# A change to a kernel

A Trainium2 kernel in raw Bass. Each change is traced through the code before it is run; then its result is given, and at the end why.

## The inputs

From the reference program:

~~~python
D_MODEL = 1024
BATCH = 1
SEQ = 256
DEPTH = 2
N_META = 16
DEEPNORM_ALPHA = (2 * DEPTH) ** 0.25
DEEPNORM_BETA = (8 * DEPTH) ** -0.25
LN_EPS = 1e-5
RG_WIDTH = 1344
RG_BLOCKS = 8
RG_BLOCK_W = RG_WIDTH // RG_BLOCKS
RG_CONV_W = 4
RG_C = 8.0
GLA_HEADS = 4
GLA_DK = D_MODEL // 2 // GLA_HEADS
GLA_DV = D_MODEL // GLA_HEADS
GLA_QK = GLA_HEADS * GLA_DK
GLA_VD = GLA_HEADS * GLA_DV
GLA_RANK = 16
GLA_TAU = 16.0
GLA_CHUNK = 64
GLA_PAD = (-N_META) % GLA_CHUNK
D_FF = 3584
N_EXPERTS = 8
TOP_K = 2
N_REC = (DEPTH + 1) // 2
N_GLA = DEPTH // 2
DEPTH_2 = 1
CHUNK = 64
Q_BLOCK = 128
EPS = 1e-6
MLA_HEADS = 8
MLA_NOPE = 64
MLA_ROPE = 32
MLA_QK = MLA_NOPE + MLA_ROPE
MLA_V = 64
MLA_Q_LORA = 384
MLA_KV_LORA = 256
ROPE_THETA = 10000.0
DIFF_HEADS = 4
DIFF_HEAD_DIM = 64
DIFF_V = 2 * DIFF_HEAD_DIM
REL_BUCKETS = 32
REL_MAX_DIST = 128
MIX_WIDTH = MLA_HEADS * MLA_V + DIFF_HEADS * DIFF_V
IN_WIDTH = sum(IN_WIDTHS)
IN_SPLITS = np.cumsum(IN_WIDTHS)[:-1].tolist()
N_GROUPS = 4
def setup_inputs(seed=0):
    out = dict(first_inputs(seed))
    for name, value in second_inputs(seed + 1).items():
        if name != "x":
            out[name + "_2"] = value
    return out
def setup_inputs(seed=0):
    import zlib
    import numpy as np
    out = dict(_drawn_inputs(seed))
    spreads = {}
    factors = {'rg_b_gates': 8.0,
     'gla_b_gate': 3.771,
     'gla_norm_g': 8.0,
     'b_ada_2': 2.726,
     'norm1_g_2': 6.603,
     'mla_cq_g_2': 8.0,
     'mla_ckv_g_2': 8.0,
     'mla_q_g_2': 8.0,
     'mla_k_g_2': 8.0,
     'diff_q_g_2': 8.0,
     'diff_k_g_2': 8.0,
     'lambda_q1_2': 8.0,
     'lambda_k1_2': 7.549,
     'lambda_q2_2': 8.0,
     'lambda_k2_2': 5.703,
     'diff_subln_g_2': 4.345,
     'norm2_g_2': 2.77,
     'b_rg_2': 7.099,
     'b_re_2': 8.0}
    for name, (base, spread) in spreads.items():
        noise = np.random.default_rng([zlib.crc32(name.encode()), seed]).standard_normal(out[name].shape)
        drawn = base * np.exp(spread * noise) if base else spread * noise
        out[name] = __import__('jax').numpy.asarray(drawn.astype(out[name].dtype))
    for name, factor in factors.items():
        out[name] = (out[name] * factor).astype(out[name].dtype)
    return out
~~~

## The kernel

This version passes the check below. Parts that the changes do not touch are left out, as marked.

~~~python
from contextlib import ExitStack
import math
import numpy as np
import concourse.bass as bass
from concourse import mybir
F32 = mybir.dt.float32
F32R = mybir.dt.float32r
I32 = mybir.dt.int32
U32 = mybir.dt.uint32
ALU = mybir.AluOpType
ACT = mybir.ActivationFunctionType
AX = mybir.AxisListType
# ... lines 13 to 15 left out
T = 272
CW = 2048
NRAW, NSPL = 4, 3
# ... lines 19 to 27 left out
TILES = [(2, 16, 0), (0, 128, 16), (1, 128, 144)]
XTILES = [(0, 128, 16), (1, 128, 144)]
QTILES = [(0, 128, 0), (1, 128, 128)]
C_ID, C_CM, C_SM, C_AM, C_IF, C_UP, C_IO, C_END = 0, 128, 256, 528, 912, 928, 1056, 1312
# ... lines 32 to 49 left out
    def up(self, *keys, by=1):
        self.n += by
        for key in keys:
            self.value[key] = self.n
        return by
    def label(self, key):
        self.value[key] = self.n
    def at(self, *key):
        return 1 if Sig.counting else self.value[key]
# ... lines 59 to 64 left out
    def take(self, e, *key):
        while self.back[self.turn] is None:
            self.turn = (self.turn + 1) % 8
        i = self.turn
        self.turn = (i + 1) % 8
        for sig, *mark in self.back[i]:
            e.wait_ge(sig.s, sig.at(*mark))
        self.back[i] = None
        assert not Sig.counting or key not in self.of, key
        self.of[key] = i
        return self.ps[i]
    def give(self, key, *backs):
        self.back[self.of[key]] = backs
# ... lines 78 to 89 left out
    def __init__(self, raw, hi, lo, pe, name=""):
        self.raw, self.hi, self.lo, self.pe, self.name = raw, hi, lo, pe, name
        self.chunks, self.split, self.index, self.stop, self.kept = [], [], {}, None, set()
    def add(self, key, rows, n, pieces, split=True, zero=False, keep=False):
        i = len(self.chunks)
        if keep:
            self.kept.add(i)
        if split:
            self.split.append(i)
        self.index[key] = i
        self.chunks.append((key, rows, n, pieces, len(self.split) - 1 if split else None, zero))
# ... lines 101 to 103 left out
def build(nc, d, out):
    ctx = ExitStack()
    sem = lambda name: ctx.enter_context(nc.semaphore(name))
    sb = lambda name, shape, dt=F32: ctx.enter_context(nc.sbuf_tensor(name, shape, dt))
    pe, act, dve, pool = (Sig(sem(f"s_{n}_done")) for n in ("pe", "act", "dve", "pool"))
    bank = Banks([ctx.enter_context(nc.psum_tensor(f"ps{i}", [128, 512], F32)) for i in range(8)])
# ... lines 110 to 112 left out
    M = Stream([Sig(sem(f"s_raw{i}_in")) for i in range(NRAW)], Sig(sem("s_hi")), Sig(sem("s_lo")), pe)
    cst = sb("cst", [128, C_END])
    with ExitStack() as own:
        right = lambda name, shape, dt=F32: own.enter_context(nc.sbuf_tensor(name, shape, dt, side="right"))
        xh = right("xh", [128, 8, T], F32R)
        xl = right("xl", [128, 8, T], F32R)
        raw = right("raw", [128, NRAW, CW])
# ... lines 120 to 123 left out
    right = lambda name, shape, dt=F32: ctx.enter_context(nc.sbuf_tensor(name, shape, dt, side="right"))
# ... lines 125 to 146 left out
    def by_rows(w, o, m, n):
        return lambda s: [(s.rearrange("p (k n) -> p k n", k=m), w[:, o:o + n].rearrange("(k p) n -> p k n", p=128))]
    def by_blocks(w, j, p):
        return lambda s: [(s.rearrange("p (i n) -> p i n", i=2), w[2 * p * j:2 * p * j + 2 * p, :].rearrange("(i p) n -> p i n", p=p))]
    w_rg, w_ro, w_gl, w_i2 = d["rg_w_in"][0], d["rg_w_out"][0], d["gla_w_in"][0], d["w_in_2"][0]
# ... lines 152 to 165 left out
    for j in range(6):
        M.add(("xr", j), 128, 8 * 224, by_rows(w_rg, 1344 + 224 * j, 8, 224))
    for j in range(4):
        M.add(("gt", j), 112, 2 * 3 * 336, gate_pieces(j), zero=True)
    for j in range(6):
        M.add(("gb", j), 128, 8 * 224, by_rows(w_rg, 224 * j, 8, 224))
    plan_ada(2)
    for j in range(6):
        M.add(("ro", j), 112, CW, by_blocks(w_ro, j, 112), keep=True)
    for j in range(14):
        M.add(("ffn", "g", j), 128, CW, by_rows(d["ffn_w_in"][0], 256 * j, 8, 256))
        M.add(("ffn", "u", j), 128, CW, by_rows(d["ffn_w_in"][0], 3584 + 256 * j, 8, 256))
        plan_ada(2 if j == 0 else 1 if j in FFN_ADA else 0)
# ... lines 179 to 194 stand in the diff
    def moe_order(ne, F):
        if F > 512:
            return [(x, e_) for e_ in range(ne) for x in "ud"]
        return [("u", 0)] + [y for e_ in range(ne) for y in [("u", e_ + 1)] * (e_ + 1 < ne) + [("d", e_)]]
    def plan_first(S, key):
        w_in, w_out = d["moe_w_in"][0], d["moe_w_out"][0]
        def chunk(x, u, nm, gi, j):
            if nm == "d":
                part = lambda v: w_out[bass.ds(v, 1), 256 * j:256 * j + 256, :].rearrange("e (p k) n -> p (e k) n", p=128)
                m = 2
            else:
                o, n = GROUPS[gi]
                o, m = o + (3584 if nm == "u" else 0), 1
                part = lambda v: w_in[bass.ds(v, 1), 128 * j:128 * j + 128, o:o + n].rearrange("e (k p) n -> p (e k) n", p=128)
            w = CW if nm == "d" else n
            pieces = lambda s, v: [(s[:, 0:w].rearrange("p (k n) -> p k n", k=m), part(v))]
            S.add((key, x, nm, gi, j, u), 128, w, pieces, split=False)
        for x in range(NP1):
            steps = [(nm, gi, j) for gi in range(len(GROUPS)) for nm in "gu" for j in range(8)]
# ... lines 214 to 255 left out
    main.pe, main.act, main.dve, main.S, main.bank = pe, act, dve, R1, bank
    second = Main()
    second.pe, second.act, second.dve, second.S, second.bank = pe, act, dve, R2, bank
    ROUNDS1, ROUNDS2 = ("m1b", "m1c", "m1d"), ("m2b", "m2c", "m2d")
    again1, again2 = Again("m1", NRING1, plan_first, ROUNDS1), Again("m2", NRING, plan_pairs, ROUNDS2)
    at = [0]
# ... lines 262 to 266 left out
    def ph(name, shape, dt=F32):
        return phase_ctx[0].enter_context(nc.sbuf_tensor(f"{name}_{at[0]}", shape, dt))
# ... lines 269 to 277 left out
    I = ph("I", [112, 12, T])
# ... lines 279 to 284 left out
    bgr = ph("bgr", [4, 128])
    ngb = ph("ngb", [128, 1024])
    bgT = ph("bgT", [128, 4])
    zT = ph("zT", [16, T])
# ... lines 289 to 294 left out
    kot = ph("kot", [128, 3, 512])
    vt = ph("vt", [128, 3, 1024])
    rt = ph("rt", [128, 2, 1024])
# ... lines 298 to 303 stand in the diff
    bias = sb("bias", [128, 4, 384])
    pf = sb("pf", [128, 2])
    w1 = dict(hh=ph("hh", [128, 2, 1024]), ahm=ph("ahm", [128, 28, 128]),
# ... lines 307 to 316 left out
    more1 = ph("more1", [128, NMORE1, CW])
# ... lines 318 to 362 left out
    def mm3(e, o, lh, ll, rh, rl, start, stop):
        e.matmul(o, lh, rh, start=start, stop=False)
        e.matmul(o, lh, rl, start=False, stop=False)
        return e.matmul(o, ll, rh, start=False, stop=stop)
    def weights(e, S, key):
        i = S.index[key]
        _, rows, n, _, s, _ = S.chunks[i]
        if s is None:
            e.wait_ge(S.raw[i % NRAW].s, S.raw[i % NRAW].at(i))
            return raw[0:rows, i % NRAW, 0:n]
        e.wait_ge(S.lo.s, S.lo.at(s))
        return whi[0:rows, s % NSPL, 0:n], wlo[0:rows, s % NSPL, 0:n]
    def used(S, key):
        return ("used", S.index[key])
    def split_hi(e, S, s):
        if s >= (len(S.split) if S.stop is None else S.stop):
            return
        i = S.split[s]
        _, rows, n, _, _, _ = S.chunks[i]
        e.wait_ge(S.raw[i % NRAW].s, S.raw[i % NRAW].at(i))
        if s >= NSPL:
            e.wait_ge(S.pe.s, S.pe.at("used", S.split[s - NSPL]))
        e.activation(whi[0:rows, s % NSPL, 0:n], raw[0:rows, i % NRAW, 0:n], ACT.Copy).then_inc(S.hi.s, S.hi.up((s,)))
    def split_half(e, S, s, half):
# ... lines 387 to 389 left out
        ins = e.tensor_tensor(wlo[:, s % NSPL, a], raw[:, i % NRAW, a], whi[:, s % NSPL, a].bitcast(F32), ALU.subtract)
        if half:
            ins.then_inc(S.lo.s, S.lo.up((s,)))
        else:
            ins.then_inc(dve.s, dve.up())
    def split_lo(e, S, s):
        if s >= (len(S.split) if S.stop is None else S.stop):
            return
        i = S.split[s]
        _, rows, n, _, _, _ = S.chunks[i]
        e.wait_ge(S.hi.s, S.hi.at(s))
        e.tensor_tensor(wlo[0:rows, s % NSPL, 0:n], raw[0:rows, i % NRAW, 0:n], whi[0:rows, s % NSPL, 0:n].bitcast(F32),
                        ALU.subtract).then_inc(S.lo.s, S.lo.up((s,)))
    def load_chunks(e, S, begin, end):
        for i in range(begin, end):
# ... lines 405 to 408 left out
            if i >= NRAW:
                p = S.chunks[i - NRAW][4]
                if p is None or i - NRAW in S.kept:
                    e.wait_ge(S.pe.s, S.pe.at("used", i - NRAW))
                else:
                    e.wait_ge(S.lo.s, S.lo.at(p))
# ... lines 415 to 417 left out
            for dst, src in pieces(slot):
                e.dma_start(dst, src).then_inc(S.raw[k].s, S.raw[k].up((i,), by=16))
# ... lines 420 to 426 left out
    def act_turn(e, key, tiles, nk, hi, gain=None, begin=0):
        c0, c1 = min(c for _, _, c in tiles), max(c + n for _, n, c in tiles)
        for k in range(begin, nk):
            p, o = bank(key, k)[:, c0:c1], hi[:, k, c0:c1]
            e.wait_ge(pe.s, pe.at(key, "T", k))
            if gain is not None and gain(k) is not None:
                e.activation(o, p, ACT.Copy, scale=gain(k)).then_inc(act.s, act.up((key, "hi", k)))
            else:
                e.activation(o, p, ACT.Copy).then_inc(act.s, act.up((key, "hi", k)))
    def dve_turn(e, key, tiles, nk, hi, lo, gain=None, begin=0):
        c0, c1 = min(c for _, _, c in tiles), max(c + n for _, n, c in tiles)
        for k in range(begin, nk):
            p, oh, ol = bank(key, k)[:, c0:c1], hi[:, k, c0:c1], lo[:, k, c0:c1]
            e.wait_ge(act.s, act.at(key, "hi", k))
            if gain is not None and gain(k) is not None:
                e.scalar_tensor_tensor(ol, p, gain(k), oh.bitcast(F32), ALU.mult, ALU.subtract).then_inc(dve.s, dve.up((key, "lo", k)))
            else:
                e.tensor_tensor(ol, p, oh.bitcast(F32), ALU.subtract).then_inc(dve.s, dve.up((key, "lo", k)))
    NTMP = 4
    def act_shift_turn(e, key, tiles, hi, gain, shift, tmp):
        c0, c1 = min(c for _, _, c in tiles), max(c + n for _, n, c in tiles)
        for k in (1, 3, 5, 7):
            x = tmp[:, k % NTMP, 0:c1 - c0]
            e.wait_ge(pe.s, pe.at(key, "T", k))
            if k >= NTMP:
                e.wait_ge(dve.s, dve.at(key, "lo", k - NTMP))
            e.activation(x, bank(key, k)[:, c0:c1], ACT.Identity, bias=shift(k), scale=gain(k)).then_inc(act.s, act.up((key, "x", k)))
            for j in (k - 1, k):
                sig = act if j % 2 else dve
                e.wait_ge(sig.s, sig.at(key, "x", j))
                e.activation(hi[:, j, c0:c1], tmp[:, j % NTMP, 0:c1 - c0], ACT.Copy).then_inc(act.s, act.up((key, "hi", j)))
    def dve_shift_turn(e, key, tiles, hi, lo, gain, shift, tmp):
        c0, c1 = min(c for _, _, c in tiles), max(c + n for _, n, c in tiles)
        def whole(k):
            e.wait_ge(pe.s, pe.at(key, "T", k))
            if k >= NTMP:
                e.wait_ge(dve.s, dve.at(key, "lo", k - NTMP))
            e.tensor_scalar(tmp[:, k % NTMP, 0:c1 - c0], bank(key, k)[:, c0:c1], gain(k), shift(k), ALU.mult, ALU.add).then_inc(
                dve.s, dve.up((key, "x", k)))
        def low(k):
            e.wait_ge(act.s, act.at(key, "hi", k))
            e.tensor_tensor(lo[:, k, c0:c1], tmp[:, k % NTMP, 0:c1 - c0], hi[:, k, c0:c1].bitcast(F32), ALU.subtract).then_inc(
# ... lines 469 to 489 left out
        for key in keys:
# ... lines 491 to 494 left out
    def pe_ada(e, j):
# ... lines 496 to 504 left out
        ins.then_inc(pe.s, pe.up(("ada", g), used(M, ("ada", j))))
        if r == 3:
            bank.give(("ada", g), (act, "ada_row", g))
    def act_ada(e, g):
# ... lines 509 to 511 left out
        e.activation(ada_row[g % 2], bank("ada", g)[:, 0:256], ACT.Copy).then_inc(act.s, act.up(("ada_row", g)))
# ... lines 513 to 533 left out
    def pe_last_two(e, key, acc, front, wkeys, x, meta, tiles=XTILES):
# ... lines 535 to 540 left out
        for t, n, cc in tiles:
            for m in range(4):
                wh, wl = w[m // 2]
# ... lines 544 to 546 left out
            ins.then_inc(pe.s, pe.up((key, "tile", t), *(used(M, k) for k in wkeys)))
# ... lines 548 to 554 left out
        for i, tiles in enumerate(groups):
# ... lines 556 to 602 left out
    def pe_turn_tiles(e, key, norm, tiles, nk, ahead, back=None):
# ... lines 604 to 644 left out
    def sp_setup(e):
        e.dma_start(cst[:, 0:C_CM], d["consts"][:, 0:C_CM]).then_inc(landed["ident"].s, landed["ident"].up(("all",), by=16))
# ... lines 647 to 649 left out
    def pool_setup(e):
# ... lines 651 to 665 left out
        e.dma_start(cst[:, C_CM:], d["consts"][:, C_CM:]).then_inc(landed["cst"].s, landed["cst"].up(("all",), by=16))
        for j in range(4):
            i = M.index["gt", j]
            p = M.chunks[i - NRAW][4]
            if p is None:
                e.wait_ge(pe.s, pe.at("used", i - NRAW))
            else:
                e.wait_ge(M.lo.s, M.lo.at(p))
# ... lines 674 to 678 left out
    def pe_spin_apart(e, key, n, width=512):
# ... lines 680 to 699 left out
    def act_setup(e):
        act_turn(e, "x0", TILES, 5, xh)
        e.wait_ge(M.raw[0].s, M.raw[0].at(0))
        for key, a in XR0:
# ... lines 704 to 712 left out
        e.activation(silp[:, :, 0:1], silc.unsqueeze(2), ACT.Silu).then_inc(act.s, act.up(("silc",)))
    def dve_setup(e):
# ... lines 715 to 717 left out
        for key, a in XR0:
            e.wait_ge(M.hi.s, M.hi.at(*key))
            e.tensor_tensor(wlo[:, 0, a], raw[:, 0, a], whi[:, 0, a].bitcast(F32), ALU.subtract).then_inc(M.lo.s, M.lo.up(key))
# ... lines 721 to 730 left out
    def pe_rg_in(e, key, back):
        for j in range(6):
            if (key, j) == ("xr", 0):
                e.wait_ge(M.lo.s, M.lo.at("first"))
                wh, wl = (a[:, 0, 0:1792].rearrange("p (k n) -> p k n", k=8) for a in (whi, wlo))
            else:
                wh, wl = (w.rearrange("p (k n) -> p k n", k=8) for w in weights(e, M, (key, j)))
            for i in range(2):
                m = 2 * j + i
                p = bank.take(e, key, m)[0:112, 0:T]
                for k in range(8):
                    if key == "xr" and m == 0:
                        if k == 4:
                            e.wait_ge(M.lo.s, M.lo.at(0))
                        e.wait_ge(dve.s, dve.at("x0", "lo", k))
                    ins = mm3(e, p, wh[:, k, 112 * i:112 * i + 112], wl[:, k, 112 * i:112 * i + 112], xh[:, k, :], xl[:, k, :],
                              k == 0, k == 7)
                ins.then_inc(pe.s, pe.up((key, m), used(M, (key, j))) if i else pe.up((key, m)))
# ... lines 749 to 751 left out
    def pe_rg(e):
        pe_rg_in(e, "xr", "conv")
        for j in range(4):
            wh, wl = (w.rearrange("p (g k n) -> p g k n", g=2, k=3) for w in weights(e, M, ("gt", j)))
            e.wait_ge(dve.s, dve.at("xc", 3 * j + 2))
            for mt in range(3):
                for g in range(2):
# ... lines 759 to 763 left out
                    ins.then_inc(pe.s, pe.up(("gt", 3 * j + mt, g), used(M, ("gt", j))))
# ... lines 765 to 770 left out
        for j in range(4):
            wh, wl = (w.rearrange("p (i n) -> p i n", i=2) for w in weights(e, M, ("ro", j)))
# ... lines 773 to 780 left out
            ins.then_inc(pe.s, pe.up(used(M, ("ro", j))))
# ... lines 782 to 787 left out
    def act_rg(e):
        s = NSPL
        def behind(m):
            e.wait_ge(dve.s, dve.at("conv", m))
            e.activation(xch[:, m, :], X2[:, m, :], ACT.Copy).then_inc(act.s, act.up(("xc", m)))
        for m in range(12):
# ... lines 794 to 800 left out
            e.activation(X1[:, m, 3:275], p, ACT.Copy).then_inc(act.s, act.up())
# ... lines 802 to 834 left out
        def high(j):
            for m in range(3 * j, 3 * j + 3):
                e.wait_ge(dve.s, dve.at("ym", m))
                e.activation(xch[:, m, :], I[:, m, :], ACT.Copy).then_inc(act.s, act.up(("yh", m)))
# ... lines 839 to 972 left out
    def pe_ffn(e):
        e.wait_ge(landed["cst"].s, landed["cst"].at("all"))
        for j in range(14):
            for nm in "gu":
                wh, wl = (w.rearrange("p (k n) -> p k n", k=8) for w in weights(e, M, ("ffn", nm, j)))
                for i in range(2):
                    p = bank.take(e, "f" + nm, 2 * j + i)[:, 0:T]
                    for k in range(8):
                        if j == 0 and nm == "g" and i == 0:
                            e.wait_ge(dve.s, dve.at("x1", "lo", k))
                        ins = mm3(e, p, wh[:, k, 128 * i:128 * i + 128], wl[:, k, 128 * i:128 * i + 128], xh[:, k, :], xl[:, k, :],
                                  k == 0, k == 7)
                    ins.then_inc(pe.s, pe.up(("f" + nm, 2 * j + i), used(M, ("ffn", nm, j))) if i else pe.up(("f" + nm, 2 * j)))
# ... lines 986 to 997 left out
        for j in range(12):
            wh, wl = (w.rearrange("p (i n) -> p i n", i=2) for w in weights(e, M, ("ffn", "d", j)))
# ... lines 1000 to 1007 left out
            ins.then_inc(pe.s, pe.up(used(M, ("ffn", "d", j))))
# ... lines 1009 to 1012 left out
        pe_turn_tiles(e, "x2", "ln1", TILES, 8, 6)
        pe.label(("end_ffn",))
    def act_ffn(e, s):
        e.wait_ge(pe.s, pe.at("end_rg"))
        e.wait_ge(dve.s, dve.at("end_rg"))
        for j in range(14):
# ... lines 1019 to 1021 left out
            for f in (2 * j, 2 * j + 1):
# ... lines 1023 to 1026 left out
                e.activation(g, bank("fg", f)[:, 0:T], ACT.Silu).then_inc(act.s, act.up(("fg", f)))
                e.wait_ge(dve.s, dve.at("fu", f))
                e.activation(fah[:, f, :], g, ACT.Copy).then_inc(act.s, act.up(("fa", f)))
# ... lines 1030 to 1039 left out
    def dve_ffn(e, s):
# ... lines 1041 to 1059 left out
        for j in range(13):
            split_lo(e, M, s)
            s += 1
        dve_ln_tiles(e, "ln1", (TILES[:2], TILES[2:]))
        split_lo(e, M, s)
        s += 1
        dve_shift_turn(e, "x2", TILES, xh, xl, ln_gain(8), ln_shift(8), ln_tmp)
# ... lines 1067 to 1070 left out
    on = vt
    def pool_gla(e):
        e.wait_ge(pe.s, pe.at("ln1", "tile", 1))
        e.dma_start(bgr[:, :], d["gla_b_gate"][0].rearrange("(a n) -> a n", a=4)).then_inc(landed["bgr"].s, landed["bgr"].up(("all",), by=16))
        e.dma_start(ngb[:, :], d["gla_norm_g"][0].rearrange("(a h) n -> a (h n)", a=1).partition_broadcast(128)).then_inc(
            landed["ngb"].s, landed["ngb"].up(("all",), by=16))
        e.wait_ge(pe.s, pe.at("end_ffn"))
        e.dma_start(wgu, d["gla_w_gate_up"][0]).then_inc(landed["wgu"].s, landed["wgu"].up(("all",), by=16))
# ... lines 1079 to 1084 stand in the diff
            m = 2 * j + i
            p = bank.take(e, key, m)[:, 0:T]
            for k in range(8):
                ins = mm3(e, p, wh[:, k, 128 * i:128 * i + 128], wl[:, k, 128 * i:128 * i + 128], xh[:, k, :], xl[:, k, :], k == 0, k == 7)
            ins.then_inc(pe.s, pe.up((key, m), used(M, (key, j))) if i else pe.up((key, m)))
            bank.give((key, m), (dve, key, m))
    def pe_tokm(e, key, j, tiles, n, tx=None):
        wh, wl = (w.rearrange("p (k n) -> p k n", k=8) for w in weights(e, M, (key, j)))
        for t, nt, cc in tiles:
            p = bank.take(e, key, j, t)[0:nt, 0:n]
            for k in range(8):
                if tx is not None and t == tiles[0][0]:
                    e.wait_ge(dve.s, dve.at(tx, "lo", k))
                ins = mm3(e, p, xh[:, k, cc:cc + nt], xl[:, k, cc:cc + nt], wh[:, k, :], wl[:, k, :], k == 0, k == 7)
            ins.then_inc(pe.s, pe.up((key, j, t), used(M, (key, j))))
            bank.give((key, j, t), (act, key, j, t))
    def pe_rows_out(e, key, acc, tiles, tx, chunks):
        for j in range(chunks):
            wh, wl = (w.rearrange("p (i n) -> p i n", i=2) for w in weights(e, M, (key, j)))
            for i in range(2):
                k = 2 * j + i
                e.wait_ge(dve.s, dve.at(tx, "lo", k))
                for t, n, cc in tiles:
                    for q in range(2):
# ... lines 1109 to 1135 stand in the diff
        pe_ada_columns(e, 2)
        pe_chan(e, "gq", 0)
        pe_chan(e, "gq", 1)
# ... lines 1139 to 1145 stand in the diff
            p = bank.take(e, "ko", t)
            for hh in range(4):
                ins = e.transpose(p[0:n, 128 * hh:128 * hh + 128], E4[:, hh, cc:cc + n], idn)
# ... lines 1149 to 1151 left out
        for t, n, cc in XTILES:
            p = bank.take(e, "sc", t)
            for hh in range(4):
                ins = e.matmul(p[:, 128 * hh:128 * hh + 128], E2[:, hh, cc:cc + 128], E1[:, hh, cc:cc + 128], start=True, stop=True)
# ... lines 1156 to 1166 stand in the diff
                p = bank.take(e, "kv", ch, pr)
                for hh in (2 * pr, 2 * pr + 1):
                    ins = e.matmul(p[:, 256 * (hh % 2):256 * (hh % 2) + 256], kot[p0:p0 + n, t, 128 * hh:128 * hh + 128],
                                   vt[p0:p0 + n, t, 256 * hh:256 * hh + 256], start=True, stop=True)
                ins.then_inc(pe.s, pe.up(("kv", ch, pr)))
                bank.give(("kv", ch, pr), (dve, "S", ch, pr))
        for t, n, cc in XTILES:
            e.wait_ge(dve.s, dve.at("S", 2 * t + 1, 1))
            for pr in range(2):
                p = bank.take(e, "o", t, pr)
                for hh in (2 * pr, 2 * pr + 1):
                    o = slice(256 * (hh % 2), 256 * (hh % 2) + 256)
                    e.matmul(p[:, o], sc[:, t, 128 * hh:128 * hh + 128], vt[:, t, 256 * hh:256 * hh + 256], start=True, stop=False)
# ... lines 1180 to 1184 left out
        pe_tokm(e, "gr", 3, XTILES, 256)
# ... lines 1186 to 1188 left out
        def turn(k, t):
            if t == 0:
                p[k] = bank.take(e, "x3", k)
            return e.transpose(p[k][:, XTILES[t][2]:XTILES[t][2] + 128], on[:, t, 128 * k:128 * k + 128], idn)
# ... lines 1193 to 1196 left out
        for k in range(8):
# ... lines 1198 to 1200 left out
            bank.give(("x3", k), (dve, "x3", "lo", k))
        acc = {(t, q): bank.take(e, "ln2", t, q) for t, _, _ in XTILES for q in range(2)}
        pe_rows_out(e, "go", acc, XTILES, "x3", 2)
        pe_ada(e, 18)
        pe_last_two(e, "ln2", acc, None, [("go", 2), ("go", 3)],
                    lambda m, cc, n: (xh[:, 4 + m, cc:cc + n], xl[:, 4 + m, cc:cc + n]), [])
        for j in range(19, 23):
            pe_ada(e, j)
        pe_ada_columns(e, 4)
# ... lines 1210 to 1220 stand in the diff
        e.activation(fl(E1), fl(E1), ACT.Ln, bias=1.0).then_inc(act.s, act.up(("ln1p",)))
        split_hi(e, M, s)
        s += 1
# ... lines 1224 to 1227 left out
        e.activation(fl(E1), fl(lg), ACT.Exp, scale=1.0 / 16).then_inc(act.s, act.up(("E1",)))
        e.activation(fl(E3), fl(bb), ACT.Exp, scale=1.0 / 16).then_inc(act.s, act.up(("E3",)))
        for j in range(4):
# ... lines 1231 to 1237 stand in the diff
                    e.activation(kot[0:n, t, :], bank("ko", t)[0:n, :], ACT.Copy).then_inc(act.s, act.up(("ko", t)))
                for t, n, _ in tiles:
                    if t == tiles[-1][0] and (key, j) != ("gr", 2):
                        split_hi(e, M, s)
                        s += 1
                    e.wait_ge(pe.s, pe.at(key, j, t))
                    e.activation(dst[0:n, t, 256 * j:256 * j + 256], bank(key, j, t)[0:n, 0:256], f).then_inc(act.s, act.up((key, j, t)))
        split_hi(e, M, s)
        s += 1
        for t, n, _ in XTILES:
            e.wait_ge(pe.s, pe.at("gr", 3, t))
            e.activation(rt[0:n, t, 768:1024], bank("gr", 3, t)[0:n, 0:256], ACT.Silu).then_inc(act.s, act.up(("gr", 3, t)))
        split_hi(e, M, s)
        s += 1
        act_turn(e, "x3", XTILES, 8, xh)
        split_hi(e, M, s)
        s += 1
        act_ln_tiles(e, "ln2", XTILES[:1], lambda: act_ada(e, 4))
        act_router_turn(e, "x4", ln_gain(16), ln_shift(16))
        act.label(("end_gla",))
        return s
# ... lines 1259 to 1275 stand in the diff
        for hh in range(4):
            e.tensor_tensor_scan(bb[:, hh, :], cst[:, C_SM:C_SM + T], lg[:, hh, :], 0.0, ALU.mult, ALU.add).then_inc(dve.s, dve.up())
        e.wait_ge(dve.s, dve.n)
# ... lines 1279 to 1289 left out
        split_lo(e, M, s)
        s += 1
        for j in range(2):
            for m in (2 * j, 2 * j + 1):
                p = bank("gk", m)[:, 0:T]
                e.wait_ge(pe.s, pe.at("gk", m))
# ... lines 1296 to 1298 left out
                e.tensor_tensor(E4[:, m, :], p, E4[:, m, :], ALU.mult).then_inc(dve.s, dve.up(("gk", m)))
        split_lo(e, M, s)
# ... lines 1301 to 1305 left out
        for j in range(2):
            for m in (2 * j, 2 * j + 1):
                p, f = bank("gq", m)[:, 0:T], 128.0 ** -0.5
                e.wait_ge(pe.s, pe.at("gq", m))
                e.scalar_tensor_tensor(E1[:, m, :], p, f, E1[:, m, :], ALU.mult, ALU.mult).then_inc(dve.s, dve.up())
                e.scalar_tensor_tensor(E3[:, m, :], p, f, E3[:, m, :], ALU.mult, ALU.mult).then_inc(dve.s, dve.up(("gq", m)))
            for _ in range(1 + j):
# ... lines 1313 to 1318 stand in the diff
            for hh in range(4):
                e.copy_predicated(sc[:, t, 128 * hh:128 * hh + 128], cst[:, C_CM:C_CM + 128].bitcast(U32),
                                  bank("sc", t)[:, 128 * hh:128 * hh + 128]).then_inc(dve.s, dve.up(("sc", t)))
        dve_ada(e, 3)
# ... lines 1323 to 1328 stand in the diff
                if ch and pr == 0:
                    e.wait_ge(dve.s, dve.n)
                for hh in (2 * pr, 2 * pr + 1):
                    o, a = Sst[:, ch, 256 * hh:256 * hh + 256], bank("kv", ch, pr)[:, 256 * (hh % 2):256 * (hh % 2) + 256]
                    if ch == 0:
                        e.tensor_copy(o, a).then_inc(dve.s, dve.up(("S", ch, pr)))
# ... lines 1335 to 1337 left out
        e.wait_ge(act.s, act.at("gr", 2, 1))
        e.wait_ge(landed["ngb"].s, landed["ngb"].at("all"))
        for t in range(2):
            e.tensor_tensor(rt[:, t, 0:768], rt[:, t, 0:768], ngb[:, 0:768], ALU.mult).then_inc(dve.s, dve.up())
        split_lo(e, M, s)
        s += 1
        for t in range(2):
            z = slice(4 * t, 4 * t + 4)
# ... lines 1346 to 1359 left out
            e.wait_ge(act.s, act.at("gr", 3, t))
            e.tensor_tensor(rt[:, t, 768:1024], rt[:, t, 768:1024], ngb[:, 768:1024], ALU.mult).then_inc(dve.s, dve.up())
            e.wait_ge(dve.s, dve.n)
            e.tensor_tensor(on[:, t, :], on[:, t, :], rt[:, t, :], ALU.mult).then_inc(dve.s, dve.up(("og", t)))
# ... lines 1364 to 1381 left out
        up = cst[:, C_UP:C_UP + 128]
        e.matmul(p[:, 0:ne], up, masks[:, 0, 0:ne], start=True, stop=True)
        e.matmul(p[:, 16:16 + ne], up, masks[:, 1, 0:ne], start=True, stop=False)
        ins = e.matmul(p[:, 16:16 + ne], one[:, :], masks[:, 0, 0:ne], start=False, stop=True)
# ... lines 1386 to 1412 left out
    def load_ring(e, C, slots, main):
        for i, (_, _, _, pieces, _, _) in enumerate(C.S.chunks):
# ... lines 1415 to 1420 left out
            for dst, src in pieces(slot):
                e.dma_start(dst, src).then_inc(C.S.raw[i % len(slots)].s, C.S.raw[i % len(slots)].up((i,), by=16))
    def load_first(e, C, main):
        place = {}
        for i, ((key, x, _, _, _, u), _, _, pieces, _, _) in enumerate(C.S.chunks):
# ... lines 1426 to 1436 left out
            for dst, src in pieces(slot, place[key, s]):
                e.dma_start(dst, src).then_inc(C.S.raw[i % NRING1].s, C.S.raw[i % NRING1].up((i,), by=16))
    def pair_weights(e, C, slots, key, m):
        both = []
        for u in range(2):
            i = C.S.index[(*key, u)]
            n = C.S.chunks[i][2]
            e.wait_ge(C.S.raw[i % len(slots)].s, C.S.raw[i % len(slots)].at(i))
# ... lines 1445 to 1450 left out
        key, rank, back, number, many = (srt[:, i, :] for i in range(5))
# ... lines 1452 to 1491 left out
    def pe_first(e, C, key, w, extra=None):
# ... lines 1493 to 1580 left out
        def up(x, before):
            for i in range(4):
                e.wait_ge(C.act.s, C.act.at(key, "part", x, i))
            a = xg1[:, x % 2]
            step = 0
            for gi, (o, n) in enumerate(GROUPS):
                for nm in "gu":
                    ps_, po = [], None
                    for j in range(8):
                        both = pair_weights(e, C, SLOTS1, (key, x, nm, gi, j), 1)
                        for what in ("mo", "om")[j % 2]:
                            if what == "o":
                                po = po or bk.take(e, key, nm + "o", x, gi)
                                for c in range(4):
                                    ins = e.matmul(po[32 * c:32 * c + 32, 0:n // 4], a[:, j, 128:160], quarter(both[0][:, 0, :], n, c),
                                                   start=j == 0, stop=j == 7)
                                continue
                            for b in range(n // 512):
                                if j == 0:
                                    ps_.append(bk.take(e, key, nm, x, gi, b))
                                for v in range(2):
                                    ins = e.matmul(ps_[b][64 * v:64 * v + 64, :], a[:, j, 64 * v:64 * v + 64],
                                                   both[v][:, 0, 512 * b:512 * b + 512], start=j == 0, stop=j == 7)
                        ins.then_inc(C.pe.s, C.pe.up(*pair_used(C, (key, x, nm, gi, j)), (key, nm, x, gi)))
                        step += 1
                        if step == 2 and before >= 0:
                            scatter(before)
                        if x + 1 < NP1 and step == 10:
                            choose_sel(x + 1)
                        if x + 1 < NP1 and 11 <= step < 15:
                            part(x + 1, step - 11)
                        if gi and nm == "g" and j == 0:
                            turn(x, gi - 1)
                        if extra is not None:
                            extra(e, x, step)
                    for b in range(n // 512):
                        bk.give((key, nm, x, gi, b), (C.act, key, "silu", x, gi, b) if nm == "g" else (C.dve, key, "mul", x, gi, b))
                    bk.give((key, nm + "o", x, gi), (C.act, key, "siluo", x, gi) if nm == "g" else (C.dve, key, "mulo", x, gi))
# ... lines 1619 to 1653 left out
    def act_first(e, C, key, w, extra=None):
        bk = C.bank
        def choose_sel(x):
# ... lines 1657 to 1660 left out
            e.activation(w["selT"][:, x % 2].rearrange("p t n -> p (t n)"), bk(key, "sel", x)[:, :], ACT.Copy).then_inc(
                C.act.s, C.act.up((key, "selT", x)))
            e.wait_ge(C.pe.s, C.pe.at(key, "sel", x))
            e.activation(w["gs"][:, x % 2, :], bk(key, "gs", x)[:, 0:2], ACT.Copy).then_inc(C.act.s, C.act.up((key, "gs", x)))
        def part(x, i):
            e.wait_ge(C.pe.s, C.pe.at(key, "part", x, i))
            e.activation(xg1[:, x % 2, 2 * i:2 * i + 2, :], bk(key, "part", x, i)[:, 0:320].rearrange("p (k n) -> p k n", k=2),
                         ACT.Copy).then_inc(C.act.s, C.act.up((key, "part", x, i)))
        def turn(x, gi):
# ... lines 1670 to 1673 left out
            for b in range(n // 512):
                e.wait_ge(C.pe.s, C.pe.at(key, "turn", x, gi, b))
                e.activation(w["ahm"][:, f + 4 * b:f + 4 * b + 4, :].rearrange("p k n -> p (k n)"), bk(key, "turn", x, gi, b)[:, :],
                             ACT.Copy).then_inc(C.act.s, C.act.up((key, "ah", x, gi, b)))
# ... lines 1678 to 1680 left out
            e.activation(v.rearrange("p (c i) n -> p i c n", i=4) if n == 2048 else v.rearrange("p (i c) n -> p i c n", c=4),
                         bk(key, "turno", x, gi)[:, 0:128 * m].rearrange("p (i c n) -> p i c n", i=m, c=4),
                         ACT.Copy).then_inc(C.act.s, C.act.up((key, "aho", x, gi)))
        def up(x):
            step = 0
            for gi, (o, n) in enumerate(GROUPS):
                for nm in "gu":
                    for j in range(8):
                        step += 1
                        if x + 1 < NP1 and step == 10:
                            choose_sel(x + 1)
                        if x + 1 < NP1 and 11 <= step < 15:
                            part(x + 1, step - 11)
                        if gi and nm == "g" and j == 0:
                            turn(x, gi - 1)
                        if extra is not None:
                            extra(e, x, step)
                    if nm == "g":
                        e.wait_ge(C.pe.s, C.pe.at(key, "g", x, gi))
                        for b in range(n // 512):
                            if gi or x:
                                y_, g_ = (x, gi - 1) if gi else (x - 1, 1)
                                e.wait_ge(C.pe.s, C.pe.at(key, "turno", y_, g_))
                            e.activation(w["sgm"][:, b, :], bk(key, "g", x, gi, b)[:, :], ACT.Silu).then_inc(
                                C.act.s, C.act.up((key, "silu", x, gi, b)))
                        e.activation(w["sgo"][:, 0:n // 4], bk(key, "go", x, gi)[:, 0:n // 4], ACT.Silu).then_inc(
                            C.act.s, C.act.up((key, "siluo", x, gi)))
# ... lines 1708 to 1724 left out
    def dve_first(e, C, key, w, r, extra=None, between=None):
# ... lines 1726 to 1747 left out
        def up(x):
            step = 0
            for gi, (o, n) in enumerate(GROUPS):
                for nm in "gu":
                    for j in range(8):
                        step += 1
                        if step == 2 and x:
                            gather_out(x - 1)
                        if extra is not None:
                            extra(e, x, step)
                e.wait_ge(C.pe.s, C.pe.at(key, "u", x, gi))
                for b in range(n // 512):
                    g = w["sgm"][:, b, :]
                    e.wait_ge(C.act.s, C.act.at(key, "silu", x, gi, b))
                    e.tensor_tensor(g, g, bk(key, "u", x, gi, b)[:, :], ALU.mult).then_inc(C.dve.s, C.dve.up((key, "mul", x, gi, b)))
                g = w["sgo"][:, 0:n // 4]
                e.wait_ge(C.act.s, C.act.at(key, "siluo", x, gi))
                e.tensor_tensor(g, g, bk(key, "uo", x, gi)[:, 0:n // 4], ALU.mult).then_inc(C.dve.s, C.dve.up((key, "mulo", x, gi)))
            choose(x + 2)
# ... lines 1767 to 1788 left out
        for r, key in enumerate(ROUNDS1):
# ... lines 1790 to 1809 left out
    def load_flag(engine, n, key, when=None):
# ... lines 1811 to 1832 left out
    def act_moe_copy(e, key, hh, src, ts=(0, 1)):
# ... lines 1834 to 1943 left out
        for nm in ("pos0", "pos1", "posr", "relb"):
            e.wait_ge(landed[nm].s, landed[nm].at("all"))
        e.tensor_copy(pf[:, :], pi[:, :]).then_inc(dve.s, dve.up(("pf",)))
        for dst, src in ((i2, pkb), (j2, pi)):
# ... lines 1948 to 1984 left out
    def pe_pairs(e, C, key, w, extra=None):
# ... lines 1986 to 2027 left out
        def up(x, before):
            e.wait_ge(C.act.s, C.act.at(key, "part", x, 1))
            u = 128 * (x % 2)
            step = 0
            for nm in "gu":
                p = bk.take(e, key, nm, x)
                for kh in range(2):
                    both = pair_weights(e, C, SLOTS, (key, x, nm, kh), 4)
                    for k in range(4):
                        kk_ = 4 * kh + k
                        for v in range(2):
                            ins = e.matmul(p[64 * v:64 * v + 64, :], xg[:, kk_, u + 64 * v:u + 64 * v + 64], both[v][:, k, :],
                                           start=kk_ == 0, stop=kk_ == 7)
                    ins.then_inc(C.pe.s, C.pe.up(*pair_used(C, (key, x, nm, kh)), (key, nm, x)))
                    step += 1
                    if step == 1 and x + 1 < NP:
                        choose_sel(x + 1)
                    if step == 2 and before >= 0:
                        scatter(before)
                    if step in (2, 3) and x + 1 < NP:
                        part(x + 1, step - 2)
                    if extra is not None:
                        extra(e, x, step)
                bk.give((key, nm, x), (C.act, key, "silu", x) if nm == "g" else (C.dve, key, "mul", x))
# ... lines 2052 to 2081 left out
    def act_pairs(e, C, key, w, extra=None):
# ... lines 2083 to 2105 left out
        def up(x):
            for step in range(1, 5):
                if step == 1 and x + 1 < NP:
                    choose_sel(x + 1)
                if step == 2:
                    e.wait_ge(C.pe.s, C.pe.at(key, "g", x))
                    if x >= 2:
                        e.wait_ge(C.pe.s, C.pe.at(key, "turn", x - 2))
                    e.activation(w["sg"][:, x % 2, :], bk(key, "g", x)[:, :], ACT.Silu).then_inc(C.act.s, C.act.up((key, "silu", x)))
                if step in (2, 3) and x + 1 < NP:
                    part(x + 1, step - 2)
                if extra is not None:
                    extra(e, x, step)
# ... lines 2119 to 2139 left out
    def dve_pairs(e, C, key, w, r, extra=None):
# ... lines 2141 to 2151 left out
        def up(x):
            for step in range(1, 5):
                if step == 4:
                    g = w["sg"][:, x % 2, :]
                    e.wait_ge(C.act.s, C.act.at(key, "silu", x))
                    e.wait_ge(C.pe.s, C.pe.at(key, "u", x))
                    e.tensor_tensor(g, g, bk(key, "u", x)[:, :], ALU.mult).then_inc(C.dve.s, C.dve.up((key, "mul", x)))
                if extra is not None:
                    extra(e, x, step)
            choose(x + 2)
# ... lines 2162 to 2191 left out
        for r, key in enumerate(ROUNDS2):
# ... lines 2193 to 2282 left out
    def act_tokm(e, key, j, tiles, s, dst, f=ACT.Copy):
# ... lines 2284 to 2459 left out
    def pe_mid(e):
# ... lines 2461 to 2473 left out
        for j in range(2):
            wh, wl = (w.rearrange("p (k n) -> p k n", k=3) for w in weights(e, M, ("uq", j)))
# ... lines 2476 to 2481 left out
        wh, wl = (w.rearrange("p (k n) -> p k n", k=2) for w in weights(e, M, ("ukv", 0)))
# ... lines 2483 to 2513 left out
        for j in range(2):
            wh, wl = (w.rearrange("p (i n) -> p i n", i=2) for w in weights(e, M, ("wo", j)))
# ... lines 2516 to 2908 left out
        M.stop = first_split
# ... lines 2910 to 2920 left out
        M.stop = len(M.split)
# ... lines 2922 to 2927 left out
        M.stop = first_split
# ... lines 2929 to 2939 left out
        M.stop = len(M.split)
# ... lines 2941 to 3010 left out
~~~

## The check

Each version is built for the chip and then run in the instruction-level simulator with its race detector on. The run must end, and the outputs must be finite and agree with the reference within bounds. A version can fail by a data race, a semaphore race, a deadlock, NaN or inf, wrong values, a read of memory that it has not written, or a refusal by the build. The simulator fills memory that was never written with NaN and refuses most reads of bytes that still belong to an earlier tile. The race detector takes semaphore waits and drains, with what follows from them, as order. Queue order serves between TensorE's matmuls and transposes, except in the row-tile case below; on another engine it does not order a compute instruction's write after an earlier compute instruction's read, whatever the distance. It also counts as data races, when nothing orders them, two engines on one PSUM bank and 32-partition quadrant, reads included; two matmuls from different row tiles of one tiling mode into one bank and quadrant; and two Pool instructions in which different Q7 cores both read or both write the same 16 partitions, the cores being counted from each operand's start partition. A wait on an engine's compute instruction covers its earlier compute instructions. Most reads of SBUF or PSUM bytes last written under another tensor's name are refused, padding included.

## Change 1, to the kernel above

~~~diff
--- before.py
+++ after.py
@@ -179,16 +179,17 @@
     plan_ada(2)
     for j in range(14):
         M.add(("ffn", "d", j), 128, CW, by_blocks(d["ffn_w_out"][0], j, 128), keep=True)
-    M.add(("gz", 0), 128, 128, by_rows(w_gl, 3072, 8, 16))
     for j in range(2):
         M.add(("gk", j), 128, CW, by_rows(w_gl, 512 + 256 * j, 8, 256))
+        if j == 0:
+            M.add(("gz", 0), 128, 128, by_rows(w_gl, 3072, 8, 16))
         plan_ada(2)
     for j in range(2):
         M.add(("gq", j), 128, CW, by_rows(w_gl, 256 * j, 8, 256))
     plan_ada(2)
     for nm, o in (("gv", 1024), ("gr", 2048)):
         for j in range(4):
-            M.add((nm, j), 128, CW, by_rows(w_gl, o + 256 * j, 8, 256))
+            M.add((nm, j), 128, CW, by_rows(w_gl, o + 256 * j, 8, 256), keep=nm == "gv")
     for j in range(4):
         M.add(("go", j), 128, CW, by_blocks(d["gla_w_out"][0], j, 128))
     plan_ada(8)
@@ -298,6 +299,7 @@
     Sst = ph("Sst", [128, 4, 1024])
     sc = ph("sc", [128, 2, 512])
     mv8 = ph("mv8", [128, 8, 2])
+    xm = ph("xm", [128, 8, 32])
     wgu = h[0:16, 2, 0:512]
     phase()
     early.close()
@@ -1079,6 +1081,17 @@
         for s in (act, dve):
             e.wait_ge(s.s, s.at("end_ffn"))
         pool_ln(e, 1)
+    def pe_first_blocks(e, key, chunk, tx, backs):
+        wh, wl = (w.rearrange("p (k n) -> p k n", k=8) for w in weights(e, M, chunk))
+        p = [bank.take(e, key, i)[:, 0:T] for i in range(2)]
+        for k in range(8):
+            e.wait_ge(dve.s, dve.at(tx, "lo", k))
+            for i in range(2):
+                ins = mm3(e, p[i], wh[:, k, 128 * i:128 * i + 128], wl[:, k, 128 * i:128 * i + 128], xh[:, k, :], xl[:, k, :],
+                          k == 0, k == 7)
+        ins.then_inc(pe.s, pe.up((key, 0), (key, 1), used(M, chunk)))
+        for i in range(2):
+            bank.give((key, i), backs[i])
     def pe_chan(e, key, j, first=None):
         wh, wl = (w.rearrange("p (k n) -> p k n", k=8) for w in weights(e, M, (key, j)))
         for i in range(2):
@@ -1109,27 +1122,44 @@
                         ins = mm3(e, acc[t, q][:, :], xh[:, k, cc:cc + n], xl[:, k, cc:cc + n],
                                   wh[:, i, 512 * q:512 * q + 512], wl[:, i, 512 * q:512 * q + 512], k == 0, k == 7)
             ins.then_inc(pe.s, pe.up((key,), used(M, (key, j))))
+    def pe_meta_values(e, j):
+        i = M.index["gv", j]
+        w = raw[:, i % NRAW, 0:CW].rearrange("p (k n) -> p k n", k=8)
+        o = slice(256 * (j % 2), 256 * (j % 2) + 256)
+        p = bank("gvm", j // 2) if j % 2 else bank.take(e, "gvm", j // 2)
+        if j == 0:
+            e.wait_ge(dve.s, dve.at("xm"))
+        for r in range(2):
+            for c in range(4):
+                ins = e.matmul(p[32 * c:32 * c + 32, o], xm[:, 4 * r + c, :], w[:, 4 * r + c, :], start=r == 0, stop=r == 1)
+        ins.then_inc(pe.s, pe.up(("gvm", j // 2), used(M, ("gv", j))))
+        if j % 2:
+            bank.give(("gvm", j // 2), (dve, "gvm", j // 2))
+    def dve_meta_values(e, b):
+        o = vt[0:16, 2, 512 * b:512 * b + 512]
+        e.wait_ge(pe.s, pe.at("gvm", b))
+        e.tensor_copy(o, bank("gvm", b)[0:16, :]).then_inc(dve.s, dve.up())
+        for c in range(1, 4):
+            e.wait_ge(dve.s, dve.n)
+            e.tensor_tensor(o, o, bank("gvm", b)[32 * c:32 * c + 16, :], ALU.add).then_inc(dve.s, dve.up(("gvm", b)))
     def pe_gla(e):
+        pe_first_blocks(e, "gk", ("gk", 0), "x2", [(dve, "gk", i) for i in range(2)])
         wh, wl = (w.rearrange("p (k n) -> p k n", k=8) for w in weights(e, M, ("gz", 0)))
         p = bank.take(e, "gz")[0:16, 0:T]
         for k in range(8):
-            e.wait_ge(dve.s, dve.at("x2", "lo", k))
             ins = mm3(e, p, wh[:, k, :], wl[:, k, :], xh[:, k, :], xl[:, k, :], k == 0, k == 7)
         ins.then_inc(pe.s, pe.up(("gz",), used(M, ("gz", 0))))
-        bank.give(("gz",), (act, "zT"))
         for j in (10, 11):
             pe_ada(e, j)
-        p = bank.take(e, "bg")
         e.wait_ge(landed["bgr"].s, landed["bgr"].at("all"))
-        e.transpose(p[:, 0:4], bgr[:, :], cst[0:4, C_ID:C_ID + 4]).then_inc(pe.s, pe.up(("bg",)))
-        bank.give(("bg",), (dve, "bgT"))
         e.wait_ge(act.s, act.at("zT"))
+        e.transpose(bank("gz")[:, 288:292], bgr[:, :], cst[0:4, C_ID:C_ID + 4]).then_inc(pe.s, pe.up(("bg",)))
+        bank.give(("gz",), (act, "zT"), (dve, "bgT"))
         e.wait_ge(landed["wgu"].s, landed["wgu"].at("all"))
         for hh in range(4):
             p = bank.take(e, "lg", hh)
             e.matmul(p[:, 0:T], wgu[:, 128 * hh:128 * hh + 128], zT[:, :], start=True, stop=True).then_inc(pe.s, pe.up(("lg", hh)))
             bank.give(("lg", hh), (dve, "lg", hh))
-        pe_chan(e, "gk", 0)
         pe_chan(e, "gk", 1)
         for j in (12, 13):
             pe_ada(e, j)
@@ -1139,7 +1169,8 @@
         for j in (14, 15):
             pe_ada(e, j)
         for j in range(2):
-            pe_tokm(e, "gv", j, TILES, 256)
+            pe_tokm(e, "gv", j, XTILES, 256)
+            pe_meta_values(e, j)
         pe_ada_columns(e, 3)
         e.wait_ge(dve.s, dve.at("gk", 3))
         for t, n, cc in TILES:
@@ -1156,11 +1187,13 @@
             ins.then_inc(pe.s, pe.up(("sc", t)))
             bank.give(("sc", t), (dve, "sc", t))
         for j in range(2, 4):
-            pe_tokm(e, "gv", j, TILES, 256)
+            pe_tokm(e, "gv", j, XTILES, 256)
+            pe_meta_values(e, j)
         for j in range(3):
             pe_tokm(e, "gr", j, XTILES, 256)
         e.wait_ge(act.s, act.at("gv", 3, 1))
         e.wait_ge(act.s, act.at("ko", 1))
+        e.wait_ge(dve.s, dve.at("gvm", 1))
         for ch in range(4):
             t, p0, n = ((2, 0, 16), (0, 0, 64), (0, 64, 64), (1, 0, 64))[ch]
             for pr in range(2):
@@ -1210,11 +1243,11 @@
         pe_turn_tiles(e, "x4", "ln2", QTILES, 8, 6, by_turns)
         pe.label(("end_gla",))
     def act_gla(e, s):
+        split_hi(e, M, s)
+        s += 1
         e.wait_ge(pe.s, pe.at("gz"))
         e.activation(zT[:, :], bank("gz")[0:16, 0:T], ACT.Copy).then_inc(act.s, act.up(("zT",)))
         act_ada(e, 2)
-        split_hi(e, M, s)
-        s += 1
         e.wait_ge(dve.s, dve.at("E1"))
         e.activation(fl(E1), fl(E1), ACT.Exp).then_inc(act.s, act.up())
         e.wait_ge(act.s, act.n)
@@ -1231,7 +1264,7 @@
             split_hi(e, M, s)
             s += 1
         act_ada(e, 3)
-        for key, tiles, dst, f in (("gv", TILES, vt, ACT.Copy), ("gr", XTILES, rt, ACT.Silu)):
+        for key, tiles, dst, f in (("gv", XTILES, vt, ACT.Copy), ("gr", XTILES, rt, ACT.Silu)):
             for j in range(4 if key == "gv" else 3):
                 for t, n, cc in TILES if (key, j) == ("gv", 2) else ():
                     e.wait_ge(pe.s, pe.at("ko", t))
@@ -1259,17 +1292,19 @@
     def dve_gla(e, s):
         e.wait_ge(pe.s, pe.at("end_ffn"))
         e.wait_ge(act.s, act.at("end_ffn"))
+        split_lo(e, M, s)
+        s += 1
         e.memset(sc[:, :, :], 0.0).then_inc(dve.s, dve.up(("zero",)))
+        e.wait_ge(dve.s, dve.at("x2", "lo", 7))
+        e.tensor_tensor(xm[:, :, :], xh[:, :, 0:32].bitcast(F32), xl[:, :, 0:32].bitcast(F32), ALU.add).then_inc(dve.s, dve.up(("xm",)))
         e.wait_ge(pe.s, pe.at("bg"))
-        e.tensor_copy(bgT[:, :], bank("bg")[:, 0:4]).then_inc(dve.s, dve.up(("bgT",)))
+        e.tensor_copy(bgT[:, :], bank("gz")[:, 288:292]).then_inc(dve.s, dve.up(("bgT",)))
         e.wait_ge(dve.s, dve.n)
         for hh in range(4):
             e.wait_ge(pe.s, pe.at("lg", hh))
             e.tensor_scalar(lg[:, hh, :], bank("lg", hh)[:, 0:T], bgT[:, hh:hh + 1], None, ALU.add).then_inc(dve.s, dve.up(("lg", hh)))
         e.wait_ge(dve.s, dve.n)
         e.scalar_tensor_tensor(fl(E1), fl(lg), -1.0, fl(lg), ALU.mult, ALU.min).then_inc(dve.s, dve.up(("E1",)))
-        split_lo(e, M, s)
-        s += 1
         e.wait_ge(act.s, act.at("ln1p"))
         e.scalar_tensor_tensor(fl(lg), fl(lg), 0.0, fl(E1), ALU.min, ALU.subtract).then_inc(dve.s, dve.up())
         e.wait_ge(dve.s, dve.n)
@@ -1313,6 +1348,7 @@
                 split_lo(e, M, s)
                 s += 1
         dve_ln_finish(e, "ln1", 1, XTILES)
+        dve_meta_values(e, 0)
         e.wait_ge(dve.s, dve.at("zero"))
         for t, n, cc in XTILES:
             e.wait_ge(pe.s, pe.at("sc", t))
@@ -1323,6 +1359,8 @@
         for j in range(6):
             split_lo(e, M, s)
             s += 1
+            if j == 3:
+                dve_meta_values(e, 1)
         for ch in range(4):
             for pr in range(2):
                 e.wait_ge(pe.s, pe.at("kv", ch, pr))
~~~

### Trace

1. The hunks in order.
- Plan: chunk ("gz",0) moves from before ("gk",0) to after it; "gv" chunks get `keep=True`.
- New SBUF tensor `xm` [128,8,32] fp32, 1024 bytes a partition.
- New `pe_first_blocks`: two PSUM banks at once, waits (dve,"x2","lo",k).
- New `pe_meta_values`: fp32 matmuls from `raw` and `xm` into "gvm" banks, four column tiles; new `dve_meta_values` writes `vt[0:16,2,:]`.
- `pe_gla`: gk0 first; the "bg" transpose goes into bank "gz" columns 288:292; the give of "gz" moves; `pe_chan(gk,0)` is removed.
- "gv" runs on XTILES plus meta values; a new wait on (dve,"gvm",1) before "kv".
- `act_gla` and `dve_gla`: one split moves to the top; `xm` is written; `bgT` is read from bank "gz"; two `dve_meta_values` calls.

2. Split order. Let ("gk",0) be split a and ("gz",0) be a+1. The last split of `dve_ffn` used to be gk0 and is now gz. The first split of `act_gla` and `dve_gla` is a+2, as before. `split_hi(a+1)` waits on PE's use of split a-2, an "ffn","d" chunk, which precedes `pe_gla`. It stands in `act_ffn`, before `e.wait_ge(pe.s, pe.at("gz"))`, and `split_lo(a+1)` stands in `dve_ffn`, before the wait on "bg"; the moved split is a+2, which waits on the use of split a-1, also an "ffn","d" chunk. PE's `weights(e, M, ("gz", 0))` is therefore met. The next split, a+2, is either ada 10 or was already next in the old order; the lines between are partly left out. The count of splits per engine is unchanged, and the old position of the moved split handled a+2, so every later split keeps its index and place.

3. Does PE need a+2 before ACT reaches it? If the ada chunks are split, ada 10 is a+2 and ada 11 is a+3, and both are used before "bg", while DVE's split of a+3 comes after its "bg" wait. In the old code ada 10 and 11 also ran before "bg" while DVE did no split before "bg", and only gz and gk0 had been split. So the ada chunks are unsplit and read from `raw`. No cycle arises from them. `load_chunks` for gz (index i+1) waits on chunk i-3, an earlier kept "d" chunk.

4. `pe_first_blocks`. It waits `dve.at("x2","lo",k)` for each k; DVE's lo waits on ACT's hi, so `xh` and `xl` are both covered, and the gz matmuls inherit that in PE order. The two groups interleave in different banks, each with its own start. The banks come back with (dve,"gk",0) and (dve,"gk",1).

5. Are there enough banks while gk0 and gk1 are held? Takes in order: gk0, gk1, gz, lg0 to lg3; ada 10 and 11 use the bank of ("ada",2), taken before `pe_gla` (its take lines are left out). That is seven, and gz and ada are given back in the meantime. Then gk2 and gk3 take banks in rotation. `take` skips only banks whose `back` is None, so after lg3 the rotation may come round to gk0's bank and wait on (dve,"gk",0). DVE's gk loop: m=0 waits pe ("gk",0), done already, then m=1; only m=2 waits on gk2. Before (dve,"gk",0) DVE needs lg0 to lg3, ACT's ln1p, E2 and E4, and the `split_lo` of a+2, which is ("gk",1), and of a+3, which is ("gq",0). None needs gk2. With seven takes before gk2, lg3 does not land on gk0's bank; dropping the "bg" take keeps the count at seven. One more take before lg3 would deadlock. Lines 496 to 504 are left out; ada 10 and 11 share group 2, as `act_ada(e, 2)` follows, so one take at most is printed evidence. ACT's split of a+3 (gq0) waits on use of a, done. The rotation closes.

6. Bank "gz" shared. ACT reads `[0:16, 0:T]`; the transpose waits `act.at("zT")` first. The transpose writes columns 288:292 on all partitions; DVE reads after pe "bg". The bank returns on both marks. Three engines touch it strictly in sequence. The transpose uses 4 rows and the gz matmuls 128 rows with 16 columns; the zT wait also orders those, as ACT waited on pe "gz".

7. `xm`. DVE reads `xh`, `xl` columns 0:32 after `dve.at("x2","lo",7)`, which covers earlier lo writes and ACT's hi writes through each `low(k)` wait. Both inputs start at partition 0. Its bytes belong to the phase's storage; the write follows waits on pe and act "end_ffn". Earlier DVE use of those bytes is covered up to lo 7 by the same wait. PE reads it after `dve.at("xm")`. Columns 16:32 are real tokens, written and finite.

8. `pe_meta_values`. For j=0: bank taken, columns 0:256, r=0 starts quadrants 0 to 3 with k=0..3, r=1 adds k=4..7. For j=1: same bank, columns 256:512. The Trainium skill page "PSUM — Partial Sum Buffer" states that a start clears the bits, not the data, of the bank on the quadrants written; j=0's group is finished, so its sums survive. All are column tiles on full rows. fp32 matmuls into `po[32 * c:32 * c + 32]` use the same form, with outputs at 0/32/64/96, which are legal column positions. Sum over c gives all eight k blocks for tokens 0:16, matching xh+xl times raw.

9. Is `raw` still the gv chunk? PE waited on lo of the chunk in `pe_tokm`, which follows hi, which follows the load. With `keep`, the reload waits on `pe.at("used", i)`; `up` overwrites the key, so the final value is the meta matmul, assuming marks are resolved from a counting pass as `Sig.counting` indicates. Does the later release deadlock? Chunk i+4 now waits on PE's use of gv j. gr0 loads after gv0's meta, gr3 after gv3's. ACT's `split_hi` of gr0 (three splits after gv1) already waits on use of gv1. The split of gr1 waits on use of gv2 and now needs only gv1's meta for its load. Splits reusing whi also wait for the later mark; ACT's split sits before its wait on tile 1 of the chunk just used, which previously waited on that same last tile. The meta matmuls need only `xm` and a bank, so PE reaches them unless the bank take blocks.

10. The gvm take. For j=0 it waits on an older bank's back: gq, ada or lg, whose DVE and ACT readers precede `dve_meta_values(e, 0)`. For j=2, order is gv0 (2), gvm0, gv1 (2), ada columns, ko (3), sc (2), gv2 (2), gvm1. Eight takes back reaches gv1 or ko banks, returned by ACT before its (gv,2) split; the ko copies come at the head of (gv,2). gvm0's bank is returned by DVE before its sc waits. With one take in ada columns, gvm0's bank recurs at sc1; `dve_meta_values(e, 0)` runs before sc and needs only gv1's meta. No cycle.

11. `dve_meta_values`. PSUM input at partition 32c with SBUF input at 0: only one SBUF input and one PSUM input, and the Trainium skill page "VectorE: DVE Perf Modes" limits the start-partition check to SBUF inputs. Each add waits `dve.n`. b=1 is placed after the fourth of six splits; PE reaches gv3 after splits gv2 and gv3, and gr splits need only earlier uses. The "kv" read of `vt[0:16,2]` follows (dve,"gvm",1), which covers b=0. `on = vt` writes touch tiles 0 and 1 only.

12. No fault was followed to a failure. The riskiest new access is the transpose into bank "gz", closed by `e.wait_ge(act.s, act.at("zT"))`; next is the late read of `raw`, closed by `keep`. The remaining risks are the bank rotation of step 5 and space for `xm`, whose total cannot be formed. The version is expected to pass.

Verdict before the run: it passes the check (chance of passing: 66 in 100).

### Result

The version passed the check.

## Why change 1 passed

A near version failed with a data race:

~~~text
PsumBankConflict: PSUM bank conflict (core 0): PE WRITE(ps3) and the earlier Activation READ(ps3) both use PSUM bank 3, partitions 0-31, and nothing orders them: the earlier instruction is Activation instruction #280 and engine PE is only synchronized with Activation instructions through #278.
Prior Instruction I-36612 : ACT Activation wait:S[s_pe_done]>=167 out=[dt.float32@zT_2_set:[[272, 16], [1, 272]]] in=[dt.float32@ps3_set:[[512, 16], [1, 272]], 0, 1, 0] func=ActivationFunctionType.Copy  update:S[s_act_done]++1
[cut]
~~~

From that version to this one:

~~~diff
--- before.py
+++ after.py
@@ -1153,7 +1153,7 @@
             pe_ada(e, j)
         e.wait_ge(landed["bgr"].s, landed["bgr"].at("all"))
+        e.wait_ge(act.s, act.at("zT"))
         e.transpose(bank("gz")[:, 288:292], bgr[:, :], cst[0:4, C_ID:C_ID + 4]).then_inc(pe.s, pe.up(("bg",)))
         bank.give(("gz",), (act, "zT"), (dve, "bgT"))
-        e.wait_ge(act.s, act.at("zT"))
         e.wait_ge(landed["wgu"].s, landed["wgu"].at("all"))
         for hh in range(4):
~~~

The weakest place was the moved transpose, `e.transpose(bank("gz")[:, 288:292], ...)`. It writes into the bank that ScalarE reads in `e.activation(zT[:, :], bank("gz")[0:16, 0:T], ACT.Copy)`. Columns 288:292 and 0:272 are disjoint, but both accesses touch the quadrant of partitions 0-31 of one bank.

The Trainium skill page "PSUM — Partial Sum Buffer" gives the rule: two engines on one bank and 32-partition quadrant collide even at different addresses, so the guard goes by bank and quadrant. The message applies the same rule.

The protecting line is `e.wait_ge(act.s, act.at("zT"))` ahead of the transpose. DVE's read follows `pe.at("bg")`, and the bank returns only on `(act, "zT"), (dve, "bgT")`.

The near version left that wait after the transpose. Its message names the ScalarE side: a Copy into `zT_2_set` from `ps3_set`, 16 partitions by 272, Activation instruction #280, with PE synchronized only through #278. The PE write is cut from the message; it is likely the transpose, the only PE write to that bank between the copy and the late wait.

In the original kernel the late wait sufficed, because the transpose had its own bank from `bank.take(e, "bg")` and the wait only had to guard the "lg" matmuls' read of `zT`. The effect on a chip was not run.

The trace in hindsight. Step 6 decided it, and step 12 named the zT wait as the closing line.

Step 10 has two miscounts. The first is "Eight takes back reaches gv1 or ko banks". By its own order, the seven takes before gvm1 are gv2 (2), sc (2) and ko (3). The eighth is the ada-columns bank or, without a take there, gv1's tile 1. The second is the list "gq, ada or lg" for j=0. In the printed order gk2, gk3, four gq and two gv0 takes stand between lg3 and that take, so lg3 is at least nine takes back and the first gq at most seven. If no held bank was skipped, the bank is an ada one or a gk one, which the list omits; DVE's gk reads also precede `dve_meta_values(e, 0)`, so the conclusion stands.

Steps 3, 5 and 10 rested on left-out `pe_ada` and `pe_ada_columns` lines, and step 9 on a guess about `Sig.counting`. Step 5's "One more take before lg3 would deadlock" was not run.

The pass settles the bank rotation, the `keep` ordering and the space for `xm`, for the build and the simulator.

To carry over. When a change drops a PSUM bank by moving a matmul or transpose into spare columns of a bank that another engine reads, check that the wait on that reader stands before the new write. Disjoint columns in one bank and quadrant give no protection.
